# A change to a kernel

A Trainium2 kernel in Tile. Each change is traced through the code before it is run; then its result is given, and at the end why.

## The inputs

From the reference program:

~~~python
D_MODEL = 1024
BATCH = 1
SEQ = 128
DEPTH = 1
DEC_BATCH = 1
DEC_SEQ = 512
PAST_LEN = 128
GRID_W = 64
FFT_GROUPS = 4
FFT_GC = 128
FFT_W = FFT_GROUPS * FFT_GC
SGU_GROUPS = 4
SGU_GC = 128
SGU_W = SGU_GROUPS * SGU_GC
SGU_CHUNK = 128
GLA_H = 4
GLA_DK = 128
GLA_DV = 256
GLA_LR = 16
GLA_GATE_NORM = 16.0
GLA_CHUNK = 64
D_FF = 2816
N_BRANCH = 3
N_ADA = 6
LN_EPS = 1e-5
SPLITS = [FFT_W, SGU_W, SGU_W, GLA_H * GLA_DK, GLA_H * GLA_DK, GLA_H * GLA_DV, GLA_H * GLA_DV, 2 * GLA_LR, N_BRANCH * D_MODEL]
D_IN = sum(SPLITS)
kernel_name = "hybrid_fourier_sgu_gla_diffusion_step"
_first_inputs = setup_inputs
_narrow_inputs = setup_inputs
~~~

The reference program's inputs, by name, type and shape:

~~~text
x_prompt: float32 [1, 128, 1024]
x_sample: float32 [1, 512, 1024]
state_gla: float32 [1, 1, 2, 4, 128, 256]
c: float32 [1, 1024]
c_ctx: float32 [1024]
w_in: float32 [1, 1024, 7712]
b_merge: float32 [1, 3, 1024]
w_fft_out: float32 [1, 512, 1024]
sgu_g: float32 [1, 512]
sgu_ws: float32 [1, 4, 128, 128]
sgu_b: float32 [1, 4, 128]
w_sgu_out: float32 [1, 512, 1024]
gla_w2: float32 [1, 2, 16, 512]
gla_b: float32 [1, 2, 512]
gla_norm_g: float32 [1, 256]
w_gla_out: float32 [1, 1024, 1024]
w_o: float32 [1, 1024, 1024]
ln1_g: float32 [1, 1024]
ln1_b: float32 [1, 1024]
w_ada: float32 [1, 1024, 6144]
b_ada: float32 [1, 6144]
w_up: float32 [1, 1024, 5632]
w_dw: float32 [1, 3, 3, 2816]
b_dw: float32 [1, 2816]
w_down: float32 [1, 2816, 1024]
ln2_g: float32 [1, 1024]
ln2_b: float32 [1, 1024]
~~~

## The kernel

This version passes the check below. Parts that the changes do not touch are left out, as marked.

~~~python
import math
from contextlib import ExitStack
import numpy as np
import concourse.bass as bass
import concourse.tile as tile
from concourse import mybir
from concourse._compat import with_exitstack
F32 = mybir.dt.float32
F32R = mybir.dt.float32r
I32 = mybir.dt.int32
U32 = mybir.dt.uint32
AF = mybir.ActivationFunctionType
ALU = mybir.AluOpType
PSUM = bass.MemoryType.PSUM
P = 128
D = 1024
KT = D // P
TP = 128
TS = 512
T = TP + TS
NT = T // P
H = 4
DK = 128
DV = 256
LR = 16
CH = 64
DFF = 2816
NF = DFF // P
PARTS = [range(0, 6), range(6, 14), range(14, 22)]
N_CHUNKS = 152
VL = DV + 2 * LR
LAG = 12
HOOK = 2, 4
FFT_FILL = 8, 2
MANUAL3 = {mybir.EngineType.PE, mybir.EngineType.DVE, mybir.EngineType.Activation}
GRID_W = 64
GRID_H = TS // GRID_W
NFQ = 258
EPS = 1e-5
ALPHA = 2.0 ** 0.25
MAGIC = float(0x5F3759DF - 0x400000 - 0x40000000)
HALVES = ((0, 320), (320, 320))
TILES = ((0, 384), (384, 256))
C_A, C_U, C_SV, C_Q, C_K, C_V, C_R, C_LR, C_GM = 0, 512, 1024, 1536, 2048, 2560, 3584, 4608, 4640
PB_ADA, PB_MERGE, PB_GLAB, PB_GNORM, PB_SGUG, PB_BDW, PB_WDW = 0, 32, 56, 64, 66, 70, 92
N_PAR = PB_WDW + 9 * NF
CI_ID, CI_MF, CI_MB, CI_SB, CI_S2 = 0, 128, 256, 384, 640
N_CST = CI_S2 + 2
# ... lines 49 to 87 left out
def pack_params(w):
    def cols(v):
        v = v.reshape(-1)
        return v.reshape(v.size // P, P).T
    ba = w["b_ada"].reshape(6, D)
    gb = w["gla_b"].reshape(2, H, DK)
    return np.concatenate(
        [cols(ba[1]), cols(ba[0]), cols(ba[4]), cols(ba[3]), cols(w["b_merge"]), cols(gb),
         cols(w["gla_norm_g"]), cols(w["sgu_g"]), cols(w["b_dw"]), cols(w["w_dw"])],
        axis=1,
    )
# ... lines 99 to 102 left out
    same = (m // CH) == (l // CH)
# ... lines 104 to 122 left out
def layer_kernel(ctx, tc, wst, wada, par, cst, ftab, ttab, cond, x, state, sgub, wst_t, rows, bg, y, snew):
    nc = tc.nc
    V, A, PE = nc.vector, nc.scalar, nc.tensor
    plan = {}
    names = {"n": 0}
    def nm(s):
        names["n"] += 1
        return f"{s}_{names['n']}"
    cp = ctx.enter_context(tc.tile_pool(name="cp", bufs=1))
    strm = ctx.enter_context(tc.tile_pool(name="strm", bufs=2))
    hp = ctx.enter_context(tc.tile_pool(name="hp", bufs=16))
    gop = ctx.enter_context(tc.tile_pool(name="gop", bufs=16))
    mp = ctx.enter_context(tc.tile_pool(name="mp", bufs=8))
    pps = ctx.enter_context(tc.tile_pool(name="pps", bufs=2, space=PSUM))
    p1s = ctx.enter_context(tc.tile_pool(name="p1s", bufs=4, space=PSUM))
    def ppt(s="pp"):
        return pps.tile([P, 2, 512], F32, tag="pp", name=nm(s))
    def p1t(s="p1"):
        return p1s.tile([P, 512], F32, tag="p1", name=nm(s))
    def ht():
        return hp.tile([P, T], F32R, tag="h", name=nm("h"))
    def got(dt=F32R):
        return gop.tile([P, T], dt, tag="go", name=nm("go"))
    def mt():
        return mp.tile([P, T], F32, tag="m", name=nm("m"))
    def pv(pp):
        return pp[:, :, 0:320]
    def tv(t):
        return t.rearrange("p (a b) -> p a b", a=2)
    def low(out, src, hi):
        V.tensor_tensor(out, src, hi.bitcast(F32), op=ALU.subtract)
    def raw_chunk(src):
        r = strm.tile([P, 1024], F32, tag="raw", name=nm("raw"))
        nc.sync.dma_start(out=r, in_=src)
        return r
    def ada_chunk(pool, i):
        r = pool.tile([P, 4 * NFQ], F32, tag="rawa", bufs=2, name=nm("rawa"))
        nc.sync.dma_start(out=r[:, 0:1024], in_=wada[i])
        return r
    def raw_weights(*spec):
        i = plan.setdefault(spec, len(plan))
        return raw_chunk(wst[i])
    def chunk(*spec):
        return split(raw_weights(*spec))
    def split(r):
        wh = strm.tile([P, 1024], F32R, tag="wh", bufs=4, name=nm("wh"))
        wl = strm.tile([P, 1024], F32R, tag="wl", bufs=4, name=nm("wl"))
        A.copy(wh, r)
        low(wl, r, wh)
        return wh, wl
    def mm3(out, l, r, start, stop):
        PE.matmul(out, lhsT=l[0], rhs=r[0], start=start, stop=False)
        PE.matmul(out, lhsT=l[0], rhs=r[1], start=False, stop=False)
        PE.matmul(out, lhsT=l[1], rhs=r[0], start=False, stop=stop)
    def sl(pair, s):
        return pair[0][:, s], pair[1][:, s]
    def proj_cm(pp, w, acts, off=0):
        for _ in proj_steps(pp, w, acts, off):
            pass
    def proj_steps(pp, w, acts, off=0):
        n = len(acts)
        for o, (g0, gn) in zip((pp[:, 0], pp[:, 1]), HALVES):
            for k in range(n):
                mm3(o[:, 0:gn], sl(w, slice(off + k * P, off + (k + 1) * P)),
                    sl(acts[k], slice(g0, g0 + gn)), k == 0, k == n - 1)
                yield
    def proj_step(banks, w, acts, k):
        for o, (g0, gn) in zip(banks, HALVES):
            mm3(o[:, 0:gn], sl(w, slice(k * P, (k + 1) * P)), sl(acts[k], slice(g0, g0 + gn)),
                k == 0, k == KT - 1)
    def newton_steps(pool, var, n, pre, scale=1.0):
        hv = pool.tile([P, n], F32, tag=pre + "hv", name=nm(pre + "hv"))
        yy = pool.tile([P, n], F32, tag=pre + "y", name=nm(pre + "y"))
        tt = pool.tile([P, n], F32, tag=pre + "t", name=nm(pre + "t"))
# ... lines 197 to 211 left out
        return yy, steps()
    def newton(pool, var, n, pre, scale=1.0):
        yy, steps = newton_steps(pool, var, n, pre, scale)
        for _ in steps:
            pass
        return yy
    def weave(*streams):
        streams = [iter(s_) for s_ in streams]
        while streams:
            for s_ in list(streams):
                try:
                    f = next(s_)
                except StopIteration:
                    streams.remove(s_)
                    continue
                if f is not None:
                    f()
    def stats(pool, src, pre):
        n = src.shape[1] // 512
        st = pool.tile([P, n, 6], F32, tag=pre + "st", name=nm(pre + "st"))
        mv = pool.tile([P, 2], F32, tag=pre + "mv", name=nm(pre + "mv"))
        for i in range(n):
            V.bn_stats(st[:, i, :], src[:, i * 512:(i + 1) * 512])
        V.bn_aggr(mv, st.rearrange("p a b -> p (a b)"))
        return mv[:, 0:1], newton(pool, mv[:, 1:2], 1, pre)
    def bc(ap, n):
        return ap.to_broadcast(list(ap.shape[:-1]) + [n])
    cs_t = cp.tile([P, N_CST], F32, name="cst")
    par_t = cp.tile([P, N_PAR], F32, name="par")
    ident = cs_t[:, CI_ID:CI_ID + P]
# ... lines 242 to 244 left out
    selb = cp.tile([P, 256], F32R, name="selb")
    half = cp.tile([P, 26], F32, name="half")
    mod = cp.tile([P, 2, KT, 4], F32, name="mod")
    csil = cp.tile([P, KT, 32], F32, name="csil")
    Tz = [cp.tile([P, P], F32, name=f"tz{i}") for i in range(2)]
    Uz = [cp.tile([P, P], F32, name=f"uz{i}") for i in range(2)]
    def pcol(base, i):
        return par_t[:, base + i:base + i + 1]
    def ada_cm(pool, which, j, raws, pa=None):
# ... lines 254 to 261 left out
        part = pool.tile([P, 256], F32, tag="adap", bufs=2, name=nm("adap"))
        A.copy(part, pa[:, 0:256])
        def spread():
            pb = pa[:, 256:260]
            for i in range(2):
                PE.matmul(pb[:, 2 * i:2 * i + 2], lhsT=part[:, i * P:(i + 1) * P], rhs=sel2,
                          start=True, stop=True)
            V.tensor_scalar(mod[:, which, j, 0:2], pb[:, 0:2], pcol(PB_ADA, 16 * which + j), 1.0,
                            op0=ALU.add, op1=ALU.add)
            V.tensor_scalar(mod[:, which, j, 2:4], pb[:, 2:4], pcol(PB_ADA, 16 * which + 8 + j), None,
                            op0=ALU.add)
        return spread
    def ada_row(pool, out, which, n0):
        pas, parts = {}, {}
        def step(g, nh, load):
            if g == 0:
                pas[nh] = p1t("adar")
            pa = pas[nh]
            for i, r in enumerate(load(n0 + nh * 4 + g)):
                PE.matmul(pa[32 * g:32 * g + 32, :], lhsT=csil[:, 2 * g + i, :], rhs=r,
                          start=(i == 0), stop=(i == 1))
        def take(nh):
            parts[nh] = pool.tile([P, 512], F32, tag="adar", bufs=2, name=nm("adar"))
            if nh:
                V.tensor_copy(parts[nh], pas[nh])
            else:
                A.copy(parts[nh], pas[nh])
        def finish(nh):
            part = parts[nh]
            brow = pool.tile([2, 512], F32, tag="brow", bufs=1, name=nm("brow"))
            nc.sync.dma_start(out=brow, in_=bg[which, nh * 512:(nh + 1) * 512].partition_broadcast(2))
            hi = pool.tile([P, 512], F32R, tag="adah", bufs=1, name=nm("adah"))
            lo = pool.tile([P, 512], F32R, tag="adal", bufs=1, name=nm("adal"))
# ... lines 295 to 303 left out
    def ada_halves(r):
        return [r[:, i * 512:(i + 1) * 512] for i in range(2)]
    def ada_pair(i):
        pair = [mt()[:, 0:512] for _ in range(2)]
        for e, r in enumerate(pair):
            nc.sync.dma_start(out=r, in_=wada[i, :, e * 512:(e + 1) * 512])
        return pair
    def norm_stats(pool, a, sums, junk, pre):
        nmu = pool.tile([P, 1], F32, tag=pre + "nmu", name=nm(pre + "nmu"))
        ssq = pool.tile([P, 1], F32, tag=pre + "ssq", name=nm(pre + "ssq"))
        if len(sums) == 2:
            V.tensor_scalar(nmu, sums[0], sums[1], -1.0 / D, op0=ALU.add, op1=ALU.mult)
        else:
            V.tensor_scalar(nmu, sums[0], -1.0 / D, None, op0=ALU.mult)
        A.activation(junk, a, AF.Square, bias=nmu, accum_out=ssq)
        return nmu, newton(pool, ssq, 1, pre, 1.0 / D)
    def modulate(hi, tmp, src, which, k, cd, eng):
        sc = mod[:, which, k, cd:cd + 1]
        sh = mod[:, which, k, 2 + cd:3 + cd]
        A.activation(hi, src, AF.Identity, bias=sh, scale=sc)
        if eng is A:
            A.activation(tmp, src, AF.Identity, bias=sh, scale=sc)
        else:
            V.tensor_scalar(tmp, src, sc, sh, op0=ALU.mult, op1=ALU.add)
    A.preload_act_table_set("natural_log_exp_and_others")
    first = {}
    with tc.tile_pool(name="p0", bufs=1, reuse_waits="tile") as p0:
        xa = p0.tile([P, NT, D], F32, name="xa")
        cc = p0.tile([P, KT, 2], F32, name="cc")
        ce = p0.tile([P, KT, 2], F32, name="ce")
        zero = p0.tile([P, P], mybir.dt.bfloat16, name="zero")
        raws = {}
        def load_ada(k):
            for i in range(2):
                r = p0.tile([P, 1024], F32, tag="wa", bufs=6, name=nm("wa"))
                nc.sync.dma_start(out=r, in_=wada[2 * k + i])
                raws[k, i] = r
        def load_first(name, spec):
            r = raw_weights(*spec)
            wh = strm.tile([P, 1024], F32R, tag="wh", bufs=4, name=nm("wh"))
            wl = strm.tile([P, 1024], F32R, tag="wl", bufs=4, name=nm("wl"))
            first[name] = wh, wl
            fill[name] = r
# ... lines 347 to 369 left out
        def col(tag, n=1):
            return p0.tile([P, n], F32, name=nm(tag))
        def fill_h(name):
            A.copy(first[name][0], fill[name])
        def fill_l(name):
            low(first[name][1], fill[name], first[name][0])
        def turn_x(t):
            pp = ppt("xT")
            flat = pp.rearrange("p a b -> p (a b)")
            for k in range(KT):
                PE.transpose(flat[:, k * P:(k + 1) * P], xa[:, t, k * P:(k + 1) * P], ident)
            return flat
        def turn_halves(t):
            out = [p1t("xT"), p1t("xT")]
            for k in range(KT):
                PE.transpose(out[k // 4][:, (k % 4) * P:(k % 4 + 1) * P], xa[:, t, k * P:(k + 1) * P], ident)
            return out
        def warm(o, n):
            for _ in range(n):
                PE.matmul(o[:, 0:P], lhsT=zero, rhs=zero, start=True, stop=True)
        def make_h(k):
            tmp = p0.tile([P, T], F32, tag="htmp", bufs=2, name=nm("htmp"))
            hi, lo = ht(), ht()
            c = slice(k * P, (k + 1) * P)
            modulate(hi[:, 0:TP], tmp[:, 0:TP], xa[:, 0, c], 0, k, 0, V)
            v4 = lambda a: a[:, TP:].rearrange("p (t n) -> p t n", n=P)
            modulate(v4(hi), v4(tmp), xa[:, 1:NT, c], 0, k, 1, V)
            low(lo, tmp, hi)
            h.append((hi, lo))
        def bn(t):
            st = p0.tile([P, 2, 6], F32, name=nm("st"))
            mv = col("mv", 2)
            ops = [lambda i=i: V.bn_stats(st[:, i, :], xa[:, t, i * 512:(i + 1) * 512]) for i in range(2)]
            return mv, ops + [lambda: V.bn_aggr(mv, st.rearrange("p a b -> p (a b)"))]
        def sums(t):
            s_ = col("sum")
            junk = p0.tile([P, D], mybir.dt.bfloat16, tag="junk", bufs=1, name=nm("junk"))
            A.activation(junk, xa[:, t, :], AF.Identity, accum_out=s_)
            return s_, col("nmu"), col("var")
        def squares(t, s_, nmu, var):
            V.tensor_scalar(nmu, s_, -1.0 / (32 * D), None, op0=ALU.mult)
            junk = p0.tile([P, D], mybir.dt.bfloat16, tag="junk", bufs=1, name=nm("junk"))
            A.activation(junk, xa[:, t, :], AF.Square, bias=nmu, scale=1.0 / 32, accum_out=var)
        def apply_v(t, mu, rs):
            V.tensor_scalar(xa[:, t, :], xa[:, t, :], mu, rs, op0=ALU.subtract, op1=ALU.mult)
        def apply_a(t, nmu, rs):
            V.tensor_scalar(nmu, nmu, 32.0, rs, op0=ALU.mult, op1=ALU.mult)
            A.activation(xa[:, t, :], xa[:, t, :], AF.Identity, bias=nmu, scale=rs)
        ada = lambda k: ada_cm(p0, 0, k, [raws[k, i] for i in range(2)])
        with tc.manual_schedule(engines=MANUAL3):
            V.memset(zero, 0.0)
            V.memset(csil, 0.0)
            for i in range(2):
                V.memset(Tz[i], 0.0)
                V.memset(Uz[i], 0.0)
            wm = p1t("warm")
            warm(wm, 70)
            A.activation(ce, cc, AF.Exp, scale=-1.0)
            s1 = sums(1)
            mv0, ops = bn(0)
            weave(ops)
            r0, st = newton_steps(p0, mv0[:, 1:2], 1, "s0")
            weave(st, [lambda: V.tensor_scalar(ce, ce, 1.0, None, op0=ALU.add), lambda: V.reciprocal(ce, ce),
                       lambda: V.tensor_tensor(csil[:, :, 0:2], cc, ce, op=ALU.mult), None, None, None,
                       lambda: squares(1, *s1)])
            apply_v(0, mv0[:, 0:1], r0)
# ... lines 436 to 441 left out
            mv4, ops = bn(4)
            weave(st1, st2, [None, lambda: squares(3, *s3)] + ops)
            apply_a(1, s1[1], r1)
            A.copy(xa[:, 0, :], t0)
            warm(wm, 72)
            r3, st3 = newton_steps(p0, s3[2], 1, "s3")
# ... lines 448 to 450 left out
            t1 = turn_x(1)
            A.copy(xa[:, 1, :], t1)
            apply_a(3, s3[1], r3)
            apply_v(4, mv4[:, 0:1], r4)
# ... lines 455 to 463 left out
            fill_h("vl0")
            A.copy(xa[:, 3, :], t3)
            fill_l("vl0")
            make_h(0)
            qb = ppt("q")
            vlast = ppt("vl")
            vb = [p1t("vl") for _ in range(NT - 1)] + [vlast[:, 0]]
            ada = lambda k: ada_cm(p0, 0, k, [raws[k, i] for i in range(2)], vlast[:, 1])
            def v_step(k):
                w, c = first[f"vl{k // 3}"], k % 3 * VL
                for t in range(NT):
                    mm3(vb[t][:, 0:VL], sl(h[k], slice(t * P, (t + 1) * P)), sl(w, slice(c, c + VL)),
                        k == 0, k == KT - 1)
            def q_step(k):
                proj_step((qb[:, 0], qb[:, 1]), first["q"], h, k)
            def refill(name):
                fill_h(name)
                fill_l(name)
# ... lines 482 to 488 left out
            for k in range(1, KT):
# ... lines 490 to 498 left out
                if k == 5:
                    w2 = [got(), got()]
                    for d in range(2):
                        A.copy(w2[d][:, 0:512], rw2[:, d * 512:(d + 1) * 512])
                        V.tensor_tensor(w2[d][64:96, 0:512], rw2[64:96, d * 512:(d + 1) * 512],
                                        w2[d][64:96, 0:512].bitcast(F32), op=ALU.subtract)
                elif k == 6:
                    wk0 = chunk("cm", "w_in", C_K)
            lr3 = got(F32)
            for t in range(NT):
                o = lr3[:, t * 96:(t + 1) * 96].rearrange("p (r c) -> p r c", r=3)
                src = vb[t][:, DV:VL].rearrange("p (r c) -> p r c", r=1).to_broadcast([P, 3, 2 * LR])
                if t % 2:
                    V.tensor_copy(o, src)
                else:
                    A.copy(o, src)
            lrT = [vlast[0:96, 1, 0:512], vlast[0:96, 0, 320:448]]
            for t in range(NT):
                PE.transpose(lrT[t // 4][:, t % 4 * P:(t % 4 + 1) * P], lr3[:, t * 96:(t + 1) * 96], ident)
            lrs = got()
            for o, c in zip(lrT, (slice(0, 512), slice(512, T))):
                A.copy(lrs[0:96, c], o)
                V.tensor_tensor(lrs[32:64, c], o[32:64], lrs[32:64, c].bitcast(F32), op=ALU.subtract)
        V.tensor_copy(selb, cs_t[:, CI_SB:CI_SB + 256])
        V.tensor_scalar(half[:, 0:24], par_t[:, PB_MERGE:PB_MERGE + 24], 0.5, None, op0=ALU.mult)
        V.tensor_scalar(half[:, 24:26], par_t[:, PB_GNORM:PB_GNORM + 2], 0.5, None, op0=ALU.mult)
    m, opened = [], {}
    fill = []
    def more(n):
        while n and fill:
            try:
                next(fill[0])
                n -= 1
            except StopIteration:
                fill.pop(0)
    def run(g):
        for _ in g:
            pass
    def gate_steps(branch, j, pool=None):
        w = chunk("cm", "w_in", C_GM + branch * D + j * P)
        pp = ppt("gm")
        yield from proj_steps(pp, w, h)
        g = pool.tile([P, T], F32, tag="gate", bufs=3, name=nm("gate")) if pool else mt()
        A.activation(tv(g), pv(pp), AF.Tanh, bias=half[:, branch * 8 + j:branch * 8 + j + 1], scale=0.5)
        opened[branch, j] = g
    def gate(pool, branch, j):
        if (branch, j) not in opened:
            run(gate_steps(branch, j, pool))
        return opened.pop((branch, j))
    oT = []
    with tc.tile_pool(name="pg", bufs=1, reuse_waits="tile") as pg:
        sm = mt()
        V.memset(sm, 1.0)
        V.memset(sm.rearrange("p (c l) -> p c l", l=CH)[:, :, 0:1], 0.0)
        def tmp_t():
            return pg.tile([P, T], F32, tag="tmp", bufs=3, name=nm("tmp"))
        def c10(t):
            return t.rearrange("p (c l) -> p c l", l=CH)
        def c5(t):
            return t.rearrange("p (s c l) -> p s c l", c=2, l=CH)
        G, qs, ks, vs, sils, prep = {}, {}, {}, {}, {}, {}
        def gates(hd, dirs=range(2)):
            for d in dirs:
                if hd:
                    zs = [p1t("zg") for _ in HALVES]
                else:
                    zp = ppt("zg")
                    zs = [zp[:, 0], zp[:, 1]]
                c0 = hd * DK
                for z, (g0, gn) in zip(zs, HALVES):
                    PE.matmul(z[:, 0:gn], lhsT=w2[d][0:96, c0:c0 + DK], rhs=lrs[0:96, g0:g0 + gn],
                              start=True, stop=True)
                bias = pcol(PB_GLAB, d * H + hd)
                e, lmin, g_ = tmp_t(), tmp_t(), got(F32)
                views = [(z[:, 0:gn], e[:, g0:g0 + gn], lmin[:, g0:g0 + gn]) for z, (g0, gn) in zip(zs, HALVES)]
                if hd == 0:
                    views = [(pv(zp), tv(e), tv(lmin))]
                for z, e_, l_ in views:
                    A.activation(e_, z, AF.Abs, bias=bias)
                    V.tensor_scalar(l_, z, bias, 0.0, op0=ALU.add, op1=ALU.min)
                A.activation(e, e, AF.Exp, scale=-1.0)
                A.activation(e, e, AF.Ln, bias=1.0)
                V.tensor_tensor(lmin, lmin, e, op=ALU.subtract)
                if d == 0:
                    V.tensor_tensor_scan(g_, data0=sm, data1=lmin, initial=0.0, op0=ALU.mult, op1=ALU.add)
                else:
                    V.tensor_tensor_scan(g_[:, ::-1], data0=sm, data1=lmin[:, ::-1], initial=0.0,
                                         op0=ALU.mult, op1=ALU.add)
                G[hd, d] = g_
        def proj_qk(hd, which):
            c0, s_, store = ((C_Q, DK ** -0.5, qs), (C_K, 1.0, ks))[which]
            dst = pg.tile([P, T], F32, tag="qk"[which], bufs=2, name=nm("qk"))
            store[hd] = dst
            if hd == 0 and which == 0:
                A.mul(tv(dst), pv(qb), s_)
                return
            w = wk0 if hd == 0 else chunk("cm", "w_in", c0 + hd * DK)
            pp = ppt("qkp")
            yield from proj_steps(pp, w, h)
            A.mul(tv(dst), pv(pp), s_)
        wvs = {}
        def proj_v(hd, ts):
            if hd not in vs:
                wv = [chunk("tm", "w_in", C_V + hd * DV, DV, k0) for k0 in (0, 4)]
                wvs[hd] = [sl(wv[kk // 4], slice((kk % 4) * DV, (kk % 4 + 1) * DV)) for kk in range(KT)]
                vs[hd] = []
            wv, v = wvs[hd], vs[hd]
            pp = ppt("vp")
            for t in ts:
                o = pp[:, t % 2, 0:DV]
                for kk in range(KT):
                    mm3(o, sl(h[kk], slice(t * P, (t + 1) * P)), wv[kk], kk == 0, kk == KT - 1)
                    yield
                v.append(keep_v(t, o))
        def keep_v(t, o):
            vt = pg.tile([P, DV], F32, tag=f"v{t}", bufs=2, name=nm("v"))
            A.copy(vt, o)
            return vt
        def proj_r(hd, i):
            w = chunk("cm", "w_in", C_R + hd * DV + i * P)
            pp = ppt("rp")
            yield from proj_steps(pp, w, h)
            sr = pg.tile([P, T], F32, tag="silr", bufs=2, name=nm("silr"))
            A.activation(tv(sr), pv(pp), AF.Tanh, scale=0.5)
            V.scalar_tensor_tensor(tv(sr), tv(sr), 1.0, pv(pp), op0=ALU.add, op1=ALU.mult)
            sils[hd, i] = sr
        def prepare(hd):
            q, k = qs.pop(hd), ks.pop(hd)
            qx = pg.tile([P, NT, 6, CH], F32, tag="qx", name=nm("qx"))
            kx = mt()
            kg, kds, dec2 = [], [], []
            for d in range(2):
                g_ = G.pop((hd, d))
                last = c10(g_)[:, :, CH - 1:CH] if d == 0 else c10(g_)[:, :, 0:1]
                dl, eg, en = tmp_t(), tmp_t(), tmp_t()
                de = pg.tile([P, 2 * NT, 1], F32, tag="dec", bufs=4, name=nm("dec"))
                d2 = pg.tile([P, NT, 1], F32, tag="dec2", bufs=4, name=nm("dec2"))
                kd, kgd = mt(), mt()
                a_, b_ = (0, 1) if d == 0 else (1, 0)
                A.activation(de, last, AF.Exp, scale=1.0 / 16)
                V.tensor_tensor(c10(dl), bc(last, CH), c10(g_), op=ALU.subtract)
                A.activation(dl, dl, AF.Exp, scale=1.0 / 16)
                dv = de.rearrange("p (s c) o -> p s c o", c=2)
                V.tensor_tensor(c5(kd)[:, :, b_], c5(k)[:, :, b_], c5(dl)[:, :, b_], op=ALU.mult)
                V.tensor_tensor(c5(kx)[:, :, a_], c5(k)[:, :, a_], c5(dl)[:, :, a_], op=ALU.mult)
                V.tensor_tensor(c5(kd)[:, :, a_], c5(kx)[:, :, a_], bc(dv[:, :, b_], CH), op=ALU.mult)
                V.tensor_tensor(d2, dv[:, :, 0], dv[:, :, 1], op=ALU.mult)
                A.activation(en, g_, AF.Exp, scale=-1.0 / 16)
                V.tensor_tensor(kgd, k, en, op=ALU.mult)
                A.activation(eg, g_, AF.Exp, scale=1.0 / 16)
                b0, b1 = (0, 3) if d == 0 else (2, 5)
                V.tensor_tensor(qx[:, :, b0:b1 + 1:3, :], c5(q), c5(eg), op=ALU.mult)
                if d == 0:
                    V.tensor_tensor(qx[:, :, 1, :], qx[:, :, 3, :], bc(dv[:, :, 0], CH), op=ALU.mult)
                else:
                    V.tensor_tensor(qx[:, :, 4, :], qx[:, :, 2, :], bc(dv[:, :, 1], CH), op=ALU.mult)
                kg.append(kgd)
                kds.append(kd)
                dec2.append(d2)
            prep[hd] = qx, kx, kg, kds, dec2
        os2 = {}
        def attend(hd, hooks=()):
            hooks = dict(hooks)
            qx, kx, kg, kds, dec2 = prep.pop(hd)
            v = vs.pop(hd)
            S = [{}, {}]
            for d in range(2):
                s0 = pg.tile([P, DV], F32, tag=f"S{d}{1 if d == 0 else 4}", name=nm("S"))
# ... lines 667 to 669 left out
            def turn(s):
                p1 = p1t("kdTp")
                for d in range(2):
                    PE.transpose(p1[:, d * P:(d + 1) * P], kds[d][:, s * P:(s + 1) * P], ident)
                kdT[s] = pg.tile([P, 256], F32, tag="kdT", bufs=4, name=nm("kdT"))
                A.copy(kdT[s], p1[:, 0:256])
            def advance(d, s):
                p1 = p1t("dS")
                PE.matmul(p1[:, 0:DV], lhsT=kdT[s][:, d * P:(d + 1) * P], rhs=v[s], start=True, stop=True)
                if s == 0:
                    so = pg.tile([P, DV], F32, tag="jk", bufs=1, name=nm("so"))
                    A.copy(so, p1[:, 0:DV])
                    nc.sync.dma_start(out=snew[d, hd], in_=so)
                else:
                    n = s + 1 if d == 0 else s - 1
                    sn = pg.tile([P, DV], F32, tag=f"S{d}{n}", name=nm("S"))
                    V.scalar_tensor_tensor(sn, S[d][s], dec2[d][:, s], p1[:, 0:DV], op0=ALU.mult, op1=ALU.add)
                    S[d][n] = sn
            ats = {}
            def scores(s):
                p1 = p1t("Ap")
                c = slice(s * P, (s + 1) * P)
                PE.matmul(p1[:, 0:P], lhsT=kg[0][:, c], rhs=qx[:, s, 0:4:3, :], start=True, stop=True)
                PE.matmul(p1[:, P:2 * P], lhsT=kg[1][:, c], rhs=qx[:, s, 2:6:3, :], start=True, stop=True)
                PE.matmul(p1[:, 2 * P:3 * P], lhsT=kx[:, c], rhs=qx[:, s, 2:4, :], start=True, stop=True)
                tz, uz = Tz[s % 2], Uz[s % 2]
                V.copy_predicated(uz, mask_b, p1[:, P:2 * P])
                V.copy_predicated(tz, mask_f, p1[:, 0:P])
                A.copy(tz[0:64, 64:128], p1[0:64, 2 * P + 64:3 * P])
                A.copy(tz[64:128, 0:64], p1[64:128, 2 * P:2 * P + 64])
                at = pg.tile([P, P], F32, tag="at", bufs=2, name=nm("at"))
                V.tensor_tensor(at, tz, uz, op=ALU.add)
                ats[s] = at
            ms = pg.tile([P, NT], F32, tag="ms", bufs=2, name=nm("ms"))
            os_ = {}
            def output(s):
                po = p1t("op")
                PE.matmul(po[:, 0:DV], lhsT=ats[s], rhs=v[s], start=True, stop=(s == 0))
                if s:
                    PE.matmul(po[:, 0:DV], lhsT=qx[:, s, 0:2, :], rhs=S[0][s], start=False, stop=False)
                    PE.matmul(po[:, 0:DV], lhsT=qx[:, s, 4:6, :], rhs=S[1][s], start=False, stop=True)
                ot = pg.tile([P, DV], F32, tag=f"o{s}", name=nm("o"))
                V.tensor_copy(ot, po[:, 0:DV])
                jk = pg.tile([P, DV], F32, tag="jk", bufs=1, name=nm("jk"))
                A.activation(jk, po[:, 0:DV], AF.Square, scale=1.0 / 16, accum_out=ms[:, s:s + 1])
                os_[s] = ot
            def go(*ops):
                for f, *a_ in ops:
                    f(*a_)
                more(1)
                hooks["n"] = hooks.get("n", 0) + 1
                if hooks["n"] in hooks:
                    gates(*hooks[hooks["n"]])
                    more(1)
            go((turn, 1))
# ... lines 725 to 742 left out
        def finish(hd):
            os_, ms = os2.pop(hd)
            rs = newton(pg, ms, NT, "go")
            for s in range(NT):
                V.tensor_scalar(os_[s], os_[s], rs[:, s:s + 1], None, op0=ALU.mult)
            prs = [p1t("oTp") for _ in range(3)]
            for s in range(NT):
                for i in range(2):
                    o = prs[i][:, s * P:(s + 1) * P] if s < 4 else prs[2][:, i * P:(i + 1) * P]
                    PE.transpose(o, os_[s][:, i * P:(i + 1) * P], ident)
            for i in range(2):
                sr = sils.pop((hd, i))
                for o, c in ((prs[i], slice(0, 512)), (prs[2][:, i * P:(i + 1) * P], slice(512, T))):
                    V.scalar_tensor_tensor(sr[:, c], o, half[:, 24 + i:25 + i], sr[:, c],
                                           op0=ALU.mult, op1=ALU.mult)
                hi, lo = got(), got()
                A.copy(hi, sr)
                low(lo, sr, hi)
                oT.append((hi, lo))
        vs[0] = [keep_v(t, vb[t][:, 0:DV]) for t in range(NT)]
        run(proj_qk(0, 0))
        gates(0)
        run(proj_qk(0, 1))
        prepare(0)
        run(proj_qk(1, 0))
        run(proj_qk(1, 1))
        for hd in range(H):
            n = hd + 1
            if hd == 0:
                fill += [proj_r(0, 0), proj_r(0, 1)] + [proj_v(1, ts_) for ts_ in ((0, 1), (2, 3), (4,))]
            elif n < H:
                fill += [proj_qk(n, 0), proj_qk(n, 1)]
            else:
                fill += [gate_steps(2, j) for j in range(3)]
            with tc.manual_schedule(engines={mybir.EngineType.PE}):
                attend(hd, {HOOK[0]: (1, (0,)), HOOK[1]: (1, (1,))} if hd == 0 else {})
                while hd == 0 and len(fill) > 3:
                    more(1)
                more(LAG)
                finish(hd)
                more(200)
            if n < H:
                prepare(n)
                if hd:
                    for ts_ in ((0, 1), (2, 3), (4,)):
                        run(proj_v(n, ts_))
                if n + 1 < H:
                    gates(n + 1)
                run(proj_r(n, 0))
                run(proj_r(n, 1))
    def merge(g, pp, j):
        if len(m) <= j:
            m.append(g)
            V.scalar_tensor_tensor(tv(g), tv(g), 1.0, pv(pp), op0=ALU.add, op1=ALU.mult)
        else:
            V.scalar_tensor_tensor(tv(g), tv(g), 1.0, pv(pp), op0=ALU.add, op1=ALU.mult)
            V.tensor_tensor(m[j], m[j], g, op=ALU.add)
    with tc.tile_pool(name="pf", bufs=1, reuse_waits="tile") as pf:
        for j in range(KT):
            g = gate(None, 2, j)
            w = chunk("cm", "w_gla_out", j * P)
            pp = ppt()
            proj_cm(pp, w, oT)
            merge(g, pp, j)
        ft = pf.tile([P, 512], F32, name="ftab")
        nc.sync.dma_start(out=ft, in_=ftab)
        csh = pf.tile([P, 256], F32R, name="csh")
        csl = pf.tile([P, 256], F32R, name="csl")
        A.copy(csh, ft[:, 0:256])
        low(csl, ft[:, 0:256], csh)
        th, tl = [], []
        for i in range(2):
            r = pf.tile([P, 4 * NFQ], F32, tag="rawa", bufs=2, name=nm("ttr"))
            nc.sync.dma_start(out=r, in_=ttab[i])
            a = pf.tile([P, 4 * NFQ], F32R, name=f"tth{i}")
            b = pf.tile([P, 4 * NFQ], F32R, name=f"ttl{i}")
            A.copy(a, r)
            low(b, r, a)
            th.append(a)
            tl.append(b)
        af = []
        mixed = {}
        def mix_in(g):
            w = chunk("cm", "w_in", C_A + g * P)
            pp = ppt("fa")
            yield from proj_steps(pp, w, h)
            ah = pf.tile([P, T], F32R, tag="ah", bufs=1, name=nm("ah"))
            al = pf.tile([P, T], F32R, tag="al", bufs=1, name=nm("al"))
            A.copy(tv(ah), pv(pp))
            low(tv(al), pv(pp), tv(ah))
            mixed[g] = ah, al
        def channel_dft(g):
            pq = {}
            for t in (1, 2, 3, 4, 0):
                if t == 0:
                    more(1)
                p1 = p1t("pq")
                mm3(p1[:, 0:256], sl(mixed[g], slice(t * P, (t + 1) * P)), (csh, csl), True, True)
                if t == 0:
                    pr = pf.tile([P, 256], F32, tag="pq0", bufs=1, name=nm("pq0"))
                    A.copy(pr, p1[:, 0:256])
                    pq[t] = pr
                else:
                    ph = pf.tile([P, 256], F32R, tag=f"pqh{t}", bufs=1, name=nm("pqh"))
                    pl = pf.tile([P, 256], F32R, tag=f"pql{t}", bufs=1, name=nm("pql"))
                    A.copy(ph, p1[:, 0:256])
                    low(pl, p1[:, 0:256], ph)
                    pq[t] = ph, pl
            return pq
        def token_dft(pq):
            aft = pf.tile([P, T], F32, tag="aft", bufs=1, name=nm("aft"))
            uv = []
            for i in range(2):
                p1 = p1t("uv")
                for t in range(4):
                    c = slice(t * NFQ, (t + 1) * NFQ)
                    mm3(p1[:, 0:NFQ], sl(pq[1 + t], slice(i * P, (i + 1) * P)), (th[i][:, c], tl[i][:, c]),
                        t == 0, t == 3)
                uv.append(p1)
            p1 = p1t("up")
            for i in range(2):
                PE.matmul(p1[:, 0:P], lhsT=pq[0][:, i * P:(i + 1) * P], rhs=ft[:, 256 + i * P:256 + (i + 1) * P],
                          start=(i == 0), stop=(i == 1))
            us = pf.tile([P, NFQ], F32, tag="us", bufs=1, name=nm("us"))
            A.copy(us, uv[0][:, 0:NFQ])
            V.tensor_copy(aft[:, 0:TP], p1[:, 0:P])
            V.tensor_tensor(aft[:, TP:TP + 257], us[:, 0:257], uv[1][:, 0:257], op=ALU.subtract)
            V.tensor_tensor(aft[:, T - 1:TP + 256:-1], us[:, 1:256], uv[1][:, 1:256], op=ALU.add)
            hi, lo = got(), got()
            A.copy(hi, aft)
            low(lo, aft, hi)
            af.append((hi, lo))
        with tc.manual_schedule(engines={mybir.EngineType.PE}):
            run(mix_in(0))
            fill += [mix_in(g) for g in range(1, 4)] + [gate_steps(0, j, pf) for j in range(2)]
            for g in range(4):
# ... lines 879 to 881 left out
                token_dft(pq)
                while g < 3 and g + 1 not in mixed:
                    more(1)
            more(100)
        w2_ = None
        for j in range(KT):
            ada_cm(pf, 1, j, [ada_chunk(pf, 16 + 2 * j + i) for i in range(2)])()
# ... lines 889 to 895 left out
    def wide(*spec):
        r = raw_weights(*spec)
        out = []
        for nh in range(2):
            c = r[:, nh * 512:(nh + 1) * 512]
            hi, lo = got()[:, 0:512], got()[:, 0:512]
            A.copy(hi, c)
            low(lo, c, hi)
            out.append((hi, lo))
        return out
    def halves(w):
        return [sl(w, slice(i * 512, (i + 1) * 512)) for i in range(2)]
    def wo_wide(kk):
        wo[kk] = wide("tm", "w_o", 0, 1024, kk)
    def wo_chunk(kk):
        wo[kk] = halves(chunk("tm", "w_o", 0, 1024, kk))
    late = ctx.enter_context(tc.tile_pool(name="late", bufs=1, reuse_waits="tile"))
    g1 = late.tile([P, 2, D], F32, tag="g12", name="g1")
    ada_step, ada_take, ada_finish = ada_row(late, g1, 0, 32)
    with tc.tile_pool(name="psg", bufs=1, reuse_waits="tile") as pq_:
        wsT = pq_.tile([P, 4, P], F32, name="wsT")
        nc.sync.dma_start(out=wsT, in_=wst_t)
        sb_bc = pq_.tile([P, 4, P], F32, name="sbbc")
# ... lines 919 to 921 left out
        for t in range(NT):
# ... lines 923 to 927 left out
            vt = pq_.tile([P, 512], F32, tag=f"sv{t}", name=nm("sv"))
# ... lines 929 to 933 left out
        for g in range(4):
# ... lines 935 to 937 left out
            u = pq_.tile([P, T], F32, tag="u", bufs=2, name=nm("u"))
# ... lines 939 to 944 left out
            vm = pq_.tile([P, T], F32, tag="vm", bufs=2, name=nm("vm"))
# ... lines 946 to 971 left out
        V.scalar_tensor_tensor(lo, m[j], 0.5, hi.bitcast(F32), op0=ALU.mult, op1=ALU.subtract)
        mm_.append((hi, lo))
    accp = ctx.enter_context(tc.tile_pool(name="acc", bufs=1, reuse_waits="tile"))
    acc = [accp.tile([P, D], F32, name=f"acc{t}") for t in range(NT)]
# ... lines 976 to 979 left out
    with tc.tile_pool(name="pl", bufs=1, reuse_waits="tile") as pl:
        lng = pl.tile([P, D], F32, name="lng")
        lnb = pl.tile([P, D], F32, name="lnb")
# ... lines 983 to 985 left out
        def mix(t, order, part=range(KT)):
            if part[0] == 0:
                pp = ppt("wo")
                pso[t] = [pp[:, 0], pp[:, 1]]
            for n in part:
                kk = order[n]
                for nh in range(2):
                    mm3(pso[t][nh], sl(mm_[kk], slice(t * P, (t + 1) * P)), wo[kk][nh], n == 0, n == KT - 1)
        sums = {}
        def evac(t, part=range(2)):
            cd = 0 if t == 0 else 1
            if part[0] == 0:
                xt = pl.tile([P, D], F32, tag="xr", bufs=2, name=nm("xr"))
                nc.sync.dma_start(out=xt, in_=x[t * P:(t + 1) * P, :])
                sums[t] = pl.tile([P, 3], F32, tag="sums", bufs=3, name=nm("sums")), xt
# ... lines 1001 to 1007 left out
        def norm(t):
            a = acc[t]
            sm_, xt = sums[t]
            nm2 = pl.tile([P, 1], F32, tag="nm2", bufs=2, name=nm("nm2"))
            for pre in ("s1", "s2"):
                nmu = pl.tile([P, 1], F32, tag=pre + "nmu", bufs=2, name=nm(pre + "nmu"))
                ssq = pl.tile([P, 1], F32, tag=pre + "ssq", bufs=2, name=nm(pre + "ssq"))
# ... lines 1015 to 1031 left out
            for nh in range(2):
                if nh == 0 or t < 3:
                    A.activation(xn[t][nh][:, 0:512], a[:, nh * 512:(nh + 1) * 512], AF.Identity, bias=nm2, scale=rs)
                else:
                    V.tensor_scalar(xn[t][nh][:, 0:512], a[:, nh * 512:(nh + 1) * 512], nmu, rs,
                                    op0=ALU.add, op1=ALU.mult)
        def turn_xn(t0, t1, ks):
            n = (t1 - t0) * P
            p1 = p1t("xT2")
            for i, k in enumerate(ks):
                for t in range(t0, t1):
                    PE.transpose(p1[:, i * n + (t - t0) * P:i * n + (t - t0 + 1) * P],
                                 xn[t][k // 4][:, (k % 4) * P:(k % 4 + 1) * P], ident)
            return {k: p1[:, i * n:(i + 1) * n] for i, k in enumerate(ks)}
        def channel(t0, t1, k, src, eng):
            n = (t1 - t0) * P
            c = slice(t0 * P, t1 * P)
            if k == len(h2):
                h2.append((got(), got()))
            tmp = pl.tile([P, 256], F32, tag="htmp", bufs=4, name=nm("htmp"))
            hi, lo = h2[k]
            modulate(hi[:, c], tmp[:, 0:n], src[k], 1, k, 0 if t0 == 0 else 1, eng)
            low(lo[:, c], tmp[:, 0:n], hi[:, c])
        def open_up(j, i):
            w = chunk("cm", "w_up", i * DFF + j * P)
            if j == 0:
                pp = ppt("up")
                up[j, i] = w, [pp[:, 0], pp[:, 1]]
            else:
                up[j, i] = w, [p1t("up")]
        def land(j, i, gi):
            if (j, i) not in landed:
                landed[j, i] = mt()
            g0, gn = TILES[gi]
            A.copy(landed[j, i][:, g0:g0 + gn], up[j, i][1][gi][:, 0:gn])
        def first_up(gi, i, ks=range(KT), js=range(2)):
            g0, gn = TILES[gi]
            for k in ks:
                for j in js:
                    w, o = up[j, i]
                    mm3(o[gi][:, 0:gn], sl(w, slice(k * P, (k + 1) * P)),
                        sl(h2[k], slice(g0, g0 + gn)), k == 0, k == KT - 1)
# ... lines 1074 to 1085 left out
        with tc.manual_schedule(engines=MANUAL3):
# ... lines 1087 to 1114 left out
            g2 = late.tile([P, 2, D], F32, tag="g12", name="g2")
# ... lines 1116 to 1126 left out
            def last_channels(k):
                x3 = turn_xn(3, 5, (k, k + 1))
                for e in range(2):
                    channel(3, 5, k + e, x3, V if e else A)
# ... lines 1131 to 1144 left out
    with tc.tile_pool(name="pu", bufs=1, reuse_waits="tile") as pu:
        lng = pu.tile([P, D], F32, name="lng2")
        lnb = pu.tile([P, D], F32, name="lnb2")
# ... lines 1148 to 1163 left out
            def tap(r, c):
                return pcol(PB_WDW, (r * 3 + c) * NF + j)
# ... lines 1166 to 1186 left out
        def contract(pr, ws, t, c0, cn, first, accum=None):
# ... lines 1188 to 1195 left out
            ftmp = pu.tile([P, 512], F32, tag="ftmp", bufs=2, name=nm("ftmp"))
# ... lines 1197 to 1216 left out
        def finish(t, nmu, steps):
            a = acc[t]
            halves_ = [slice(i * 512, (i + 1) * 512) for i in range(2)]
            rs, st = steps
            weave(st, [None, None] + [
                lambda c=c: V.scalar_tensor_tensor(a[:, c], a[:, c], nmu, lng[:, c], op0=ALU.add, op1=ALU.mult)
                for c in halves_])
            for c in halves_:
                V.scalar_tensor_tensor(a[:, c], a[:, c], rs, lnb[:, c], op0=ALU.mult, op1=ALU.add)
                nc.sync.dma_start(out=y[t * P:(t + 1) * P, c], in_=a[:, c])
        def last_down(t, nh):
            if t < NT - 1:
                if nh == 0:
                    sums[t] = pu.tile([P, 2], F32, tag="sums", bufs=NT, name=nm("sums"))
# ... lines 1231 to 1234 left out
                junk = pu.tile([P, D], mybir.dt.bfloat16, tag="junk", bufs=1, name=nm("junk"))
                nmu = pu.tile([P, 1], F32, tag="nmu", bufs=2, name=nm("nmu"))
                ssq = pu.tile([P, 1], F32, tag="ssq", bufs=2, name=nm("ssq"))
# ... lines 1238 to 1241 left out
            if nh == 0:
                stat["st"] = pu.tile([P, 4, 6], F32, name="st4")
# ... lines 1244 to 1248 left out
            if nh:
                mv = pu.tile([P, 2], F32, name="mv4")
                nmu = pu.tile([P, 1], F32, tag="nmu", bufs=2, name=nm("nmu"))
# ... lines 1252 to 1258 left out
def kernel(**inputs):
# ... lines 1260 to 1283 left out
    for name, v in ins.items():
        v = np.ascontiguousarray(v)
        arrays[f"in_{name}"] = v
        args.append(nc.dram_tensor(f"in_{name}", v.shape, mybir.dt.from_np(v.dtype), kind="ExternalInput").ap())
    args.append(nc.dram_tensor("out_y", (T, D), F32, kind="ExternalOutput").ap())
    args.append(nc.dram_tensor("out_s", (2, H, DK, DV), F32, kind="ExternalOutput").ap())
# ... lines 1290 to 1296 left out
~~~

## The check

Each version is built for the chip and then run in the instruction-level simulator with its race detector on. The run must end, and the outputs must be finite and agree with the reference within bounds. A version can fail by a data race, a semaphore race, a deadlock, NaN or inf, wrong values, a read of memory that it has not written, or a refusal by the build. The simulator fills memory that was never written with NaN and refuses most reads of bytes that still belong to an earlier tile. Tile gives a tile its slot at its first write; tiles of one tag take their slots in the order in which the code first writes them, while other ready work may be reordered; a deadlock over slots is found when the kernel is built. The race detector takes semaphore waits and drains, with what follows from them, as order. Queue order serves between TensorE's matmuls and transposes, except in the row-tile case below; on another engine it does not order a compute instruction's write after an earlier compute instruction's read, whatever the distance. It also counts as data races, when nothing orders them, two engines on one PSUM bank and 32-partition quadrant, reads included; two matmuls from different row tiles of one tiling mode into one bank and quadrant; and two Pool instructions in which different Q7 cores both read or both write the same 16 partitions, the cores being counted from each operand's start partition. A wait on an engine's compute instruction covers its earlier compute instructions. Most reads of SBUF or PSUM bytes last written under another tensor's name are refused, padding included.

## Change 1, to the kernel above

~~~diff
--- before.py
+++ after.py
@@ -502,26 +502,15 @@
                         A.copy(w2[d][:, 0:512], rw2[:, d * 512:(d + 1) * 512])
                         V.tensor_tensor(w2[d][64:96, 0:512], rw2[64:96, d * 512:(d + 1) * 512],
                                         w2[d][64:96, 0:512].bitcast(F32), op=ALU.subtract)
+                elif k == 3:
+                    V.tensor_copy(selb, cs_t[:, CI_SB:CI_SB + 256])
+                    V.tensor_scalar(half[:, 0:24], par_t[:, PB_MERGE:PB_MERGE + 24], 0.5, None, op0=ALU.mult)
+                    V.tensor_scalar(half[:, 24:26], par_t[:, PB_GNORM:PB_GNORM + 2], 0.5, None, op0=ALU.mult)
+                    sm = mt()
+                    V.memset(sm, 1.0)
+                    V.memset(sm.rearrange("p (c l) -> p c l", l=CH)[:, :, 0:1], 0.0)
                 elif k == 6:
                     wk0 = chunk("cm", "w_in", C_K)
-            lr3 = got(F32)
-            for t in range(NT):
-                o = lr3[:, t * 96:(t + 1) * 96].rearrange("p (r c) -> p r c", r=3)
-                src = vb[t][:, DV:VL].rearrange("p (r c) -> p r c", r=1).to_broadcast([P, 3, 2 * LR])
-                if t % 2:
-                    V.tensor_copy(o, src)
-                else:
-                    A.copy(o, src)
-            lrT = [vlast[0:96, 1, 0:512], vlast[0:96, 0, 320:448]]
-            for t in range(NT):
-                PE.transpose(lrT[t // 4][:, t % 4 * P:(t % 4 + 1) * P], lr3[:, t * 96:(t + 1) * 96], ident)
-            lrs = got()
-            for o, c in zip(lrT, (slice(0, 512), slice(512, T))):
-                A.copy(lrs[0:96, c], o)
-                V.tensor_tensor(lrs[32:64, c], o[32:64], lrs[32:64, c].bitcast(F32), op=ALU.subtract)
-        V.tensor_copy(selb, cs_t[:, CI_SB:CI_SB + 256])
-        V.tensor_scalar(half[:, 0:24], par_t[:, PB_MERGE:PB_MERGE + 24], 0.5, None, op0=ALU.mult)
-        V.tensor_scalar(half[:, 24:26], par_t[:, PB_GNORM:PB_GNORM + 2], 0.5, None, op0=ALU.mult)
     m, opened = [], {}
     fill = []
     def more(n):
@@ -547,9 +536,6 @@
         return opened.pop((branch, j))
     oT = []
     with tc.tile_pool(name="pg", bufs=1, reuse_waits="tile") as pg:
-        sm = mt()
-        V.memset(sm, 1.0)
-        V.memset(sm.rearrange("p (c l) -> p c l", l=CH)[:, :, 0:1], 0.0)
         def tmp_t():
             return pg.tile([P, T], F32, tag="tmp", bufs=3, name=nm("tmp"))
         def c10(t):
@@ -557,45 +543,58 @@
         def c5(t):
             return t.rearrange("p (s c l) -> p s c l", c=2, l=CH)
         G, qs, ks, vs, sils, prep = {}, {}, {}, {}, {}, {}
+        def gate_chain(hd, d):
+            if hd or not d:
+                zs = [p1t("zg") for _ in HALVES]
+            else:
+                zp = ppt("zg")
+                zs = [zp[:, 0], zp[:, 1]]
+            c0 = hd * DK
+            for z, (g0, gn) in zip(zs, HALVES):
+                PE.matmul(z[:, 0:gn], lhsT=w2[d][0:96, c0:c0 + DK], rhs=lrs[0:96, g0:g0 + gn],
+                          start=True, stop=True)
+            yield
+            bias = pcol(PB_GLAB, d * H + hd)
+            e, lmin, g_ = tmp_t(), tmp_t(), got(F32)
+            views = [(z[:, 0:gn], e[:, g0:g0 + gn], lmin[:, g0:g0 + gn]) for z, (g0, gn) in zip(zs, HALVES)]
+            if d and not hd:
+                views = [(pv(zp), tv(e), tv(lmin))]
+            for z, e_, l_ in views:
+                A.activation(e_, z, AF.Abs, bias=bias)
+                V.tensor_scalar(l_, z, bias, 0.0, op0=ALU.add, op1=ALU.min)
+            yield
+            A.activation(e, e, AF.Exp, scale=-1.0)
+            A.activation(e, e, AF.Ln, bias=1.0)
+            V.tensor_tensor(lmin, lmin, e, op=ALU.subtract)
+            if d == 0:
+                V.tensor_tensor_scan(g_, data0=sm, data1=lmin, initial=0.0, op0=ALU.mult, op1=ALU.add)
+            else:
+                V.tensor_tensor_scan(g_[:, ::-1], data0=sm, data1=lmin[:, ::-1], initial=0.0,
+                                     op0=ALU.mult, op1=ALU.add)
+            G[hd, d] = g_
+            yield
         def gates(hd, dirs=range(2)):
             for d in dirs:
-                if hd:
-                    zs = [p1t("zg") for _ in HALVES]
-                else:
-                    zp = ppt("zg")
-                    zs = [zp[:, 0], zp[:, 1]]
-                c0 = hd * DK
-                for z, (g0, gn) in zip(zs, HALVES):
-                    PE.matmul(z[:, 0:gn], lhsT=w2[d][0:96, c0:c0 + DK], rhs=lrs[0:96, g0:g0 + gn],
-                              start=True, stop=True)
-                bias = pcol(PB_GLAB, d * H + hd)
-                e, lmin, g_ = tmp_t(), tmp_t(), got(F32)
-                views = [(z[:, 0:gn], e[:, g0:g0 + gn], lmin[:, g0:g0 + gn]) for z, (g0, gn) in zip(zs, HALVES)]
-                if hd == 0:
-                    views = [(pv(zp), tv(e), tv(lmin))]
-                for z, e_, l_ in views:
-                    A.activation(e_, z, AF.Abs, bias=bias)
-                    V.tensor_scalar(l_, z, bias, 0.0, op0=ALU.add, op1=ALU.min)
-                A.activation(e, e, AF.Exp, scale=-1.0)
-                A.activation(e, e, AF.Ln, bias=1.0)
-                V.tensor_tensor(lmin, lmin, e, op=ALU.subtract)
-                if d == 0:
-                    V.tensor_tensor_scan(g_, data0=sm, data1=lmin, initial=0.0, op0=ALU.mult, op1=ALU.add)
-                else:
-                    V.tensor_tensor_scan(g_[:, ::-1], data0=sm, data1=lmin[:, ::-1], initial=0.0,
-                                         op0=ALU.mult, op1=ALU.add)
-                G[hd, d] = g_
-        def proj_qk(hd, which):
-            c0, s_, store = ((C_Q, DK ** -0.5, qs), (C_K, 1.0, ks))[which]
+                run(gate_chain(hd, d))
+        def scaled(hd, which, banks):
+            s_, store = ((DK ** -0.5, qs), (1.0, ks))[which]
             dst = pg.tile([P, T], F32, tag="qk"[which], bufs=2, name=nm("qk"))
             store[hd] = dst
-            if hd == 0 and which == 0:
-                A.mul(tv(dst), pv(qb), s_)
-                return
-            w = wk0 if hd == 0 else chunk("cm", "w_in", c0 + hd * DK)
+            if isinstance(banks, tuple):
+                for o, (g0, gn) in zip(banks, HALVES):
+                    A.mul(dst[:, g0:g0 + gn], o[:, 0:gn], s_)
+            else:
+                A.mul(tv(dst), pv(banks), s_)
+        def proj_qk(hd, which, w=None):
+            if w is None:
+                w = chunk("cm", "w_in", (C_Q, C_K)[which] + hd * DK)
             pp = ppt("qkp")
             yield from proj_steps(pp, w, h)
-            A.mul(tv(dst), pv(pp), s_)
+            scaled(hd, which, pp)
+        def keep_v(t, o, copy):
+            vt = pg.tile([P, DV], F32, tag=f"v{t}", bufs=2, name=nm("v"))
+            copy(vt, o)
+            return vt
         wvs = {}
         def proj_v(hd, ts):
             if hd not in vs:
@@ -609,11 +608,7 @@
                 for kk in range(KT):
                     mm3(o, sl(h[kk], slice(t * P, (t + 1) * P)), wv[kk], kk == 0, kk == KT - 1)
                     yield
-                v.append(keep_v(t, o))
-        def keep_v(t, o):
-            vt = pg.tile([P, DV], F32, tag=f"v{t}", bufs=2, name=nm("v"))
-            A.copy(vt, o)
-            return vt
+                v.append(keep_v(t, o, A.copy))
         def proj_r(hd, i):
             w = chunk("cm", "w_in", C_R + hd * DV + i * P)
             pp = ppt("rp")
@@ -759,13 +754,43 @@
                 A.copy(hi, sr)
                 low(lo, sr, hi)
                 oT.append((hi, lo))
-        vs[0] = [keep_v(t, vb[t][:, 0:DV]) for t in range(NT)]
-        run(proj_qk(0, 0))
-        gates(0)
-        run(proj_qk(0, 1))
-        prepare(0)
-        run(proj_qk(1, 0))
-        run(proj_qk(1, 1))
+        with tc.manual_schedule(engines=MANUAL3):
+            lr3, lrs = got(F32), got()
+            lrT = [vlast[0:96, 1, 0:512], vlast[0:96, 0, 320:448]]
+            copies = [A.copy, V.tensor_copy]
+            for t in range(NT):
+                o = lr3[:, t * 96:(t + 1) * 96].rearrange("p (r c) -> p r c", r=3)
+                src = vb[t][:, DV:VL].rearrange("p (r c) -> p r c", r=1).to_broadcast([P, 3, 2 * LR])
+                copies[t % 2](o, src)
+            v0 = {t: keep_v(t, vb[t][:, 0:DV], copies[t % 2]) for t in range(2)}
+            for t in range(NT):
+                PE.transpose(lrT[t // 4][:, t % 4 * P:(t % 4 + 1) * P], lr3[:, t * 96:(t + 1) * 96], ident)
+            kb = p1t("k"), p1t("k")
+            for k in range(5):
+                proj_step(kb, wk0, h, k)
+            for o, c in zip(lrT, (slice(0, 512), slice(512, T))):
+                A.copy(lrs[0:96, c], o)
+                V.tensor_tensor(lrs[32:64, c], o[32:64], lrs[32:64, c].bitcast(F32), op=ALU.subtract)
+            for t in (2, 3):
+                v0[t] = keep_v(t, vb[t][:, 0:DV], copies[t % 2])
+            scaled(0, 0, qb)
+            v0[4] = keep_v(4, vb[4][:, 0:DV], V.tensor_copy)
+            vs[0] = [v0[t] for t in range(NT)]
+            wq1 = chunk("cm", "w_in", C_Q + DK)
+            chains = [gate_chain(0, d) for d in range(2)]
+            for k in range(5, KT):
+                if k < 7:
+                    next(chains[k - 5])
+                proj_step(kb, wk0, h, k)
+            next(chains[0])
+            next(chains[0])
+            scaled(0, 1, kb)
+            next(chains[1])
+            next(chains[1])
+            wk1 = chunk("cm", "w_in", C_K + DK)
+            prepare(0)
+            run(proj_qk(1, 0, wq1))
+            run(proj_qk(1, 1, wk1))
         for hd in range(H):
             n = hd + 1
             if hd == 0:
~~~

### Trace

**Step 1. Hunks.**
- Hunk 1, p0 loop: a branch `elif k == 3` receives the writes of `selb` and `half`, plus `sm = mt()` and its two memsets. The `lr3`/`lrT`/`lrs` block leaves p0.
- Hunk 2: `sm` leaves the start of pg.
- Hunk 3: `gates` becomes the generator `gate_chain` with three yields. Head 0, d=0 now takes two `p1` tiles, and d=1 takes a `pp` tile. `scaled` is split from `proj_qk`, and `keep_v` gains a `copy` argument.
- Hunk 4: `proj_v` passes `A.copy`.
- Hunk 5: a `manual_schedule(MANUAL3)` block in pg holds the `lr3` work, the v copies, K projection into `kb` (two `p1` banks), both chains, `prepare(0)` and head 1's q and k. Among the tags concerned are `p1` (4), `pp` (2), `tmp` (3), `go` (16), `m` (8), `wh`/`wl` (4) and `raw` (2).

**Step 2. Moved constants.** Are `cs_t` and `par_t` filled by k=3? `ada_cm` already reads `pcol(PB_ADA, ...)` from `par_t`, and `turn_x` reads `ident` from `cs_t`. The loads themselves are in left-out lines, so whether the tables arrive in one transfer is not visible and is not guessed. Readers of `selb` and `half` are `ada_row` and `gate_steps`/`finish`, all later in the code. `sm` is first written by `V.memset(sm, 1.0)` whole, then column 0 of each 64-column group. The scan reads it later under the same name. The branch chain is `if k == 5 / elif k == 3 / elif k == 6`, and `range(1, KT)` meets each once, so `sm` is always bound.

**Step 3. `m` slots.** `sm` is live as before through the gates. `prepare(0)` adds `kx`, two `kd` and two `kgd`, making 6 of 8. `rw2` is sliced to column 1024, so it is no 640-wide `m` tile. Nothing grows.

**Step 4. PSUM `p1` in code order.** At the loop's end vb[0..3] hold all four slots. `kb` is first written at `proj_step(kb, wk0, h, 0)`. Does it have two free slots? vb[0] is read by the `lr3` copy t=0 (ScalarE) and `keep_v(0)` (`copies[0]`). vb[1] is read by t=1 and `keep_v(1)` on VectorE. All four reads stand before the transposes and `kb`. So two slots come free without anything later on PE. Live then: vb[2], vb[3], kb0, kb1.
At k=5 `next(chains[0])` takes two more through `if hd or not d`. vb[2] and vb[3] are finished by `for t in (2, 3)`, which stands before. For their input these copies wait only for matmuls already done. Live: kb0, kb1, z0, z1, exactly four. No further `p1` tile is asked for in this block.

**Step 5. PSUM `pp`.** `qb` and `vlast` hold both. At k=6 `next(chains[1])` writes `zp`. It needs one of them gone: `scaled(0, 0, qb)` is earlier and is `qb`'s last read. Then `proj_qk(1, 0, wq1)` needs the other: `vlast` is last read by the `lrs` copies and `v0[4]`, both earlier. `proj_qk(1, 1, wk1)` needs `zp`'s slot, whose Abs and `tensor_scalar` precede. Each request is met by releases earlier in the code, and every dependency points backwards, so fixed orders on three engines form no cycle.

**Step 6. Does a transpose spoil vb[4] before it is copied?** vb[4] is `vlast[:, 0]`, columns 0 to 287. lrT[1] occupies columns 320 to 447 of that bank, partitions 0 to 95. The PSUM page of the Trainium skill says that only bits are cleared over the bank and that unwritten bytes keep their data. vb[4]'s group ended at k=7, so `v0[4]` still reads its sums. PE, ScalarE and VectorE share this bank: lr3 read t=4 (ScalarE), transpose (PE), `A.copy(lrs...)`, VectorE subtract, `V.tensor_copy` of v4. All go through the one tensor `vlast`, and Tile serialises same-bank pairs of two engines within a tensor.

**Step 7. Accumulation of `kb`.** For k=0, `mm3` starts each of two banks with columns 0:320. k=1..4 follow; k=5 comes after chain 0's matmuls; k=6 after chain 1's; k=7 stops. Chain matmuls go to other tiles, therefore other banks, so no bit of `kb` is cleared. Each half finishes with 24 matmuls, as `proj_steps` gave. The tuple `kb = p1t("k"), p1t("k")` passes `isinstance(banks, tuple)`, and `A.mul(dst[:, g0:g0 + gn], o[:, 0:gn], s_)` fills 0:320 and 320:640. `qb` is one tile and takes the `pv` branch with scale DK ** -0.5.

**Step 8. Generator counts.** chains[0] gets a `next` at k=5 and two afterwards: three calls against three yields. chains[1] gets one at k=6 and two. Neither raises StopIteration, and `G[hd, d] = g_` runs before the third yield. `prepare(0)` pops both.

**Step 9. `tmp`, three slots.** Chain 0 takes e and lmin, both finished by its scan before chain 1 writes. Chain 1's e takes the third slot, and lmin takes one that chain 0's subtract or scan released. In `prepare`, d=0: dl, en, eg. d=1's dl needs one release; dl of d=0 is last read by the `kx` product, earlier on VectorE. en and eg of d=1 follow the `kgd` and `qx` products. At most three are live, so the fixed order holds.

**Step 10. Weight tiles.** `wh` before: q, vl0, vl1, vl2, then wk0 in vl0's place. `wq1` needs vl1 (last v_step k=5), and `wk1` needs another of q and vl2 (k=7). All are PE work from p0. Specs are C_Q+128 then C_K+128 after C_K, so `plan` numbers them in the old order. The `raw` tiles of `wk0`, `wq1` and `wk1` are each freed by copy and `low` in `split`, and `rw2` by its reads at k=5.

**Step 11. `go` and operands.** First writes are w2[0], w2[1], lr3, lrs, g, g: six of 16. lrs partitions 0:96 are written before the gate matmul reads `lrs[0:96, ...]`; columns 0:512 and 512:640 cover T. `V.tensor_copy` of fp32 PSUM into SBUF `v` is legal, and the broadcast read existed before. The Abs and min reads of split z pairs touch one bank from two engines, on one tensor each, so they are serialised.

**Step 12. pg tiles over p0 memory.** v, q and tmp tiles now sit early in a fixed order. Do they wait for something behind them? p0's readers (`make_h`, the ada work) are all earlier in the code, and `fill` being rebound to a list matters not: `fill_h` is not called afterwards. pg's tags and sizes are unchanged.

**Step 13. Weighing.** No fault was found. The riskiest new access is the `kb`/zg/`zp` reuse of full PSUM under three fixed engine orders. `for t in (2, 3): v0[t] = keep_v(...)` and `scaled(0, 0, qb)`, both ahead of the chains, close it. What stays open is the left-out loading of `cs_t` and `par_t` before k=3. The forecast is a pass.

Verdict before the run: it passes the check (chance of passing: 87 in 100).

### Result

The version passed the check.

## Why change 1 passed

A near version deadlocked:

~~~text
DeadlockException: Deadlock detected!
Tile S_293_1836 (needed by I-1837, InstDMACopy from kernel.py::662) is waiting for a slot of tag 'S01' of pool 'pg' (bufs=1); all of that tag's slots are held by S_159_1160.
Tile S_294_1838 (needed by I-1839, InstDMACopy from kernel.py::662) is waiting for a slot of tag 'S14' of pool 'pg' (bufs=1); all of that tag's slots are held by S_160_1162.
Tile raw_220_1374 (needed by I-1375, InstDMACopy from kernel.py::156) is waiting for a slot of tag 'raw' of pool 'strm' (bufs=2); all of that tag's slots are held by raw_136_1009, raw_164_1170.
[cut]
~~~

From that version to this one:

~~~diff
--- before.py
+++ after.py
@@ -784,7 +784,7 @@
                 proj_step(kb, wk0, h, k)
             next(chains[0])
-            next(chains[1])
             next(chains[0])
             scaled(0, 1, kb)
+            next(chains[1])
             next(chains[1])
             wk1 = chunk("cm", "w_in", C_K + DK)
~~~

The place that could most easily break is the `tmp` tag, `bufs=3`, under the fixed ScalarE and VectorE orders. In each chain the second `next` writes `e` and `lmin`. The third runs Exp, Ln, the subtract and the scan, which are their last readers. Here both remaining `next(chains[0])` calls precede `scaled(0, 1, kb)` and the second `next(chains[1])`. So `e` and `lmin` of chain 0 are finished before chain 1 needs a third and a fourth tile.

The near version advanced `chains[1]` between those two calls. Chain 0 then held two slots and chain 1's `e` the third. Chain 1's `lmin`, first written by `V.tensor_scalar`, waited for a slot. The subtract and scan that release chain 0's tiles stood behind it on VectorE, whose order `manual_schedule(engines=MANUAL3)` keeps. That is a cycle.

The printed part of the message names only `S01`, `S14` and `raw` waits, which are likely downstream; the `tmp` wait is likely in the cut part. The moved `next(chains[1])` is the only difference, so the run ties the deadlock to it. The deciding rule comes from the code (`bufs=3` and the fixed order) with the checker's slot rule: a tile takes its slot at its first write.

On a chip. No chip run of this version is shown, and a pass in the simulator leaves that open.

The trace in hindsight. The forecast was right. Step 9 decided it: chain 0's two `tmp` tiles are finished by its scan before chain 1 writes, and the count of three slots holds on recount. The other counts also hold: four `p1` tiles at k=5, 24 matmuls per half of `kb`, three `next` calls per chain, six `m` tiles. Step 13 named the full PSUM as the riskiest access; the near run shows that the `tmp` order was a real edge, which step 9 had closed. Step 2 rested on left-out lines for the loading of `cs_t` and `par_t` and for the use of `selb` in `ada_row`; the pass settles that doubt for the checker.

To carry over. When generator stages are interleaved inside a block that fixes the engine orders, count the live tiles of each tag at every `next`, and check that the last reader of the slot to be reused stands before the new tile's first write.
